# A change to a kernel

A Trainium2 kernel in raw Bass. Each change is traced through the code before it is run; then its result is given, and at the end why.

## The inputs

From the reference program:

~~~python
D_MODEL = 1024
BATCH = 1
SEQ = 256
DEPTH = 2
GRID_W = 64
CTX_LEN = 256
HEAD_DIM = 64
N_HEADS_A = 8
N_KV_A = 2
N_HEADS_B = 8
N_HEADS_C = 8
N_KV_C = 2
MIX_WIDTH = HEAD_DIM * (N_HEADS_A + N_HEADS_B + N_HEADS_C)
Q_BLOCK = 128
NB_ROWS = 8
NB_COLS = 16
WINDOW = 128
ROPE_THETA = 10000.0
EPS = 1e-6
IN_SIZES = (
    N_HEADS_A * HEAD_DIM, N_KV_A * HEAD_DIM, N_KV_A * HEAD_DIM,
    N_HEADS_B * HEAD_DIM, N_HEADS_B * HEAD_DIM, N_HEADS_B * HEAD_DIM,
    N_HEADS_C * HEAD_DIM, N_KV_C * HEAD_DIM, N_KV_C * HEAD_DIM,
    MIX_WIDTH,
)
IN_WIDTH = sum(IN_SIZES)
NSA_HEADS = 8
NSA_KV_GROUPS = 2
NSA_REP = NSA_HEADS // NSA_KV_GROUPS
CMP_LEN = 32
CMP_STRIDE = 16
CMP_HIDDEN = 128
SEL_BLOCK = 64
SEL_TOPK = 16
WINDOW_2 = 512
MOBA_HEADS = 8
MOBA_BLOCK = 256
MOBA_TOPK = 3
D_FF = 2816
NEG = -1e30
TINY = 1e-30
FORCE_BONUS = 1e4
NSA_WIDTH = NSA_HEADS * HEAD_DIM
NSA_KV_WIDTH = NSA_KV_GROUPS * HEAD_DIM
MOBA_WIDTH = MOBA_HEADS * HEAD_DIM
def setup_inputs(seed=0):
    out = dict(first_inputs(seed))
    for name, value in second_inputs(seed + 1).items():
        if name != "x":
            out[name + "_2"] = value
    return out
def setup_inputs(seed=0):
    import zlib
    import numpy as np
    out = dict(_drawn_inputs(seed))
    spreads = {}
    factors = {'q_norm_a': 8.0,
     'k_norm_a': 8.0,
     'rpb_b': 8.0,
     'sink_c': 8.0,
     'ffn1_norm_2': 8.0,
     'mix_norm_2': 8.0,
     'cmpk_pos_2': 8.0,
     'cmpv_pos_2': 12.953,
     'ffn2_norm_2': 8.0,
     'final_norm_2': 31.999}
    for name, (base, spread) in spreads.items():
        noise = np.random.default_rng([zlib.crc32(name.encode()), seed]).standard_normal(out[name].shape)
        drawn = base * np.exp(spread * noise) if base else spread * noise
        out[name] = __import__('jax').numpy.asarray(drawn.astype(out[name].dtype))
    for name, factor in factors.items():
        out[name] = (out[name] * factor).astype(out[name].dtype)
    return out
~~~

## The kernel

This version passes the check below. Parts that the changes do not touch are left out, as marked.

~~~python
from contextlib import ExitStack
from dataclasses import asdict, dataclass
import numpy as np
import concourse.bass as bass
from concourse import mybir
F32 = mybir.dt.float32
F32R = mybir.dt.float32r
ACT = mybir.ActivationFunctionType
ALU = mybir.AluOpType
AX = mybir.AxisListType
P = 128
D = 1024
KT = D // P
T = 256
TT = T // P
HD = 64
# ... lines 17 to 19 left out
GRID_W = 64
NB_ROWS, NB_COLS = 8, 16
assert T // GRID_W <= NB_ROWS
LAYERS = 2
# ... lines 24 to 27 left out
PW = 256
# ... lines 29 to 44 left out
class Stage:
# ... lines 46 to 50 left out
    units: int = 0
# ... lines 52 to 60 left out
COUNTED = ("panels", "steps", "ticks", "units", "groups", "pairs", "turns", "norms", "xtiles", "merges", "cmps", "tiles")
# ... lines 62 to 65 left out
def block1_stages(l):
# ... lines 67 to 70 left out
        of = [token_tiles(m, j, ctx) for j in pairs_of(m)]
# ... lines 72 to 78 left out
    def attn(m):
        ada = ADA_IN[m][2] if ctx else 0
        return Stage("attn" + m, l, panels=ada, ticks=ada,
                     units=24 if ctx else 16, groups=12 if ctx else 8, pairs=8 if ctx else 4)
# ... lines 83 to 87 left out
def block2_stages():
    down = Stage("down1", 0, panels=DOWN_PANELS, steps=4, ticks=DOWN_PANELS + 3)
    return [Stage("up1", 0, panels=FT, steps=FT, ticks=FT), down,
# ... lines 91 to 97 left out
            Stage("attn", 0, panels=2 * D // PW, ticks=2 * D // PW, units=24, groups=12, pairs=8),
# ... lines 99 to 104 left out
    one = {}
    at = dict.fromkeys(COUNTED, 0)
# ... lines 107 to 114 left out
    two = {}
    start = dict(at)
    for s in block2_stages():
        s.at = dict(at)
        two[s.name] = s
# ... lines 120 to 125 left out
def tick_tables():
    of_panel, of_step = {}, {}
    for s in [*ONE.values(), *TWO.values()]:
        p, q, t = s.at["panels"], s.at["steps"], s.at["ticks"]
        if s.name.startswith("down"):
# ... lines 131 to 133 left out
            for i, e in enumerate(DOWN_STEP_ENDS):
                of_step[q + i] = t + ends.index(e) + 1
            assert len(ends) == s.ticks
            continue
# ... lines 138 to 161 left out
def turn_slots(m, nq):
    if m == "B":
        slots = [[], [], [], []]
    elif m == "C":
        slots = [[("q", 2), ("q", 3)], [("k", 0), ("k", 1)], [("q", 0), ("q", 1)], []]
        slots = slots if nq == 4 else [slots[2], slots[1], [], []]
    elif nq == 4:
# ... lines 169 to 186 left out
for _name, _n in (("ones", P), ("sel", 2), ("eps", 1), ("ident", P),
# ... lines 188 to 206 left out
def program(nc, ctx, xin, smallg, small1, small2, consts, rpb, weights, out):
    def sb(name, cols, dt=F32):
        return ctx.enter_context(nc.sbuf_tensor(name, [P, cols], dt))
    def sem(name):
        return ctx.enter_context(nc.semaphore(name))
# ... lines 212 to 246 left out
    psum = ctx.enter_context(nc.psum_tensor("bank", [P, 8 * 512], F32))
    banks = [psum[:, i * 512:(i + 1) * 512] for i in range(8)]
    def const(name, rows=slice(0, P)):
        a, b = CONST[name]
        return cst[rows, a:b]
    ident, ones, eps = const("ident"), const("ones"), const("eps")
# ... lines 253 to 282 left out
    scores, negmax, exped, normed = sem("scores"), sem("negmax"), sem("exped"), sem("probs_normed")
    probT, probT_out, pv = sem("probs_turned"), sem("probs_turned_out"), sem("values_added")
    omul, uhi, usplit = sem("heads_gated"), sem("u_hi_ready"), sem("u_split_ready")
# ... lines 286 to 295 left out
    inv_cols, scale_rows, inva_ready = sem("token_inverses"), sem("token_inverses_over_rows"), sem("latent_inverses_copied")
    pool_tile, q_roped = sem("latents_normed_by_gpsimd"), sem("queries_roped")
    folded, fold_out = sem("column_groups_added"), sem("added_groups_read")
    gate_last, gate_tanh, gate_last_out = sem("gate_last_quarter"), sem("gate_last_tanh"), sem("gate_last_quarter_out")
    x_weighted = sem("residual_weighted")
# ... lines 301 to 306 stand in the diff
        loaded[0]: (0, 16), loaded[1]: (0, 16), gates_in: (16, 0), compress_in[0]: (16, 0), compress_in[1]: (48, 0),
        hi_ready: (2 * (L["panels"] - len(PLAIN)), 4), lo_ready: (2 * (L["panels"] - len(PLAIN)), 4),
        folded: (3, 0), fold_out: (3, 0),
        tick: (L["ticks"], 2), tile_done: (L["tiles"], 0), freed: (L["steps"], 2),
        sqa_ready: (4 * L["norms"], 0), acca_ready: (L["norms"], 0), std_ready: (L["norms"], 0), suma_done: (L["norms"], 0), pool_chain: (2 * (L["norms"] - 1), 0),
# ... lines 312 to 314 left out
        scores: (L["units"], 0), negmax: (L["units"], 0), exped: (L["units"], 0), normed: (L["units"], 0),
        probT: (L["groups"], 0), probT_out: (L["groups"], 0), pv: (L["groups"], 0),
        omul: (L["pairs"], 0), uhi: (L["pairs"], 0), usplit: (L["pairs"], 0), roped: (4, 0),
# ... lines 318 to 325 left out
    def now(s, n):
        if Place.layer is not None:
            n = n + Place.layer * grows[s][0]
        if Place.turn is not None and grows[s][1]:
            n = n + Place.turn * grows[s][1]
        return n
    class Chain:
        def __init__(self, s):
            self.s, self.n = s, 0
        def next(self):
            self.n += 1
            return now(self.s, self.n)
# ... lines 338 to 387 left out
    def step_main(s):
        return psum[:, 1024 * (s % 2):1024 * (s % 2) + 1024].rearrange("p (c t) -> p c t", c=2)[:, :, 0:T]
    def step_rest(s):
        return psum[:, 1024 * (s % 2):1024 * (s % 2) + 1024].rearrange("p (c t) -> p c t", c=2)[:, :, T:2 * T]
# ... lines 392 to 401 left out
    class Unit:
# ... lines 403 to 405 left out
        blocks: list
# ... lines 407 to 409 left out
    class Step:
        units: list
        copies: list
        adds: list
        pair: int
        first: bool
        last: bool
        deferred: list
        cmp: bool = False
# ... lines 419 to 426 left out
        one = bias[:, a:a + T]
# ... lines 428 to 431 left out
        one = bias[:, BIASES:BIASES + P]
# ... lines 433 to 435 left out
    def attention_plan(blk, mixer, with_ctx):
        steps, pairs = [], []
# ... lines 438 to 440 left out
        if blk == 1:
            gqa = mixer != "B"
            def context():
                for p in range(NPAIR):
                    idx = p // 2 if gqa else p
                    units, adds = [], []
                    for e in range(2):
                        h = 2 * p + e
                        keys = k_split(idx, e, 512, T, 2 * T)
                        units.append(Unit([(q_split(p, e, T + qt * P), keys, qt * T, T) for qt in range(TT)],
# ... lines 451 to 456 left out
                    steps.append(Step(units, [(0, 512)], adds, len(pairs), True, True, [(qt, qt * P) for qt in range(TT)]))
# ... lines 458 to 460 left out
            for p in range(NPAIR):
                idx = p // 2 if gqa else p
                for qt in range(TT):
                    units, adds = [], []
                    for e in range(2):
# ... lines 466 to 471 left out
                        units.append(Unit([(q_split(p, e, qt * P), k_split(idx, e, 512, 0, 512), 0, 512)],
# ... lines 473 to 478 left out
                    steps.append(Step(units, [(0, 512)], adds, len(pairs), qt == 0, qt == 1, [(0, qt * P)]))
# ... lines 480 to 483 left out
        for p in range(NPAIR):
            g = p // 2
            for qt in range(TT):
                w = (qt + 1) * P
                units, adds = [], []
                for e in range(2):
                    h = 2 * p + e
                    units.append(Unit([(q_split(p, e, qt * P), k_split(2 * k + g, e, T, 0, w), k * T, w) for k in range(2)],
# ... lines 492 to 500 left out
                steps.append(Step(units, copies, adds, len(pairs), qt == 0, qt == 1, [], cmp=qt == 0))
            pairs.append((p, 0))
        for p in range(NPAIR):
            units, adds = [], []
            for e in range(2):
                units.append(Unit([(q_split(p, e, T + qt * P), k_split(4 + p, e, T, 0, (qt + 1) * P), qt * T, (qt + 1) * P)
# ... lines 507 to 514 left out
            steps.append(Step(units, [(0, T), (T + P, P)], adds, len(pairs), True, True, [(qt, qt * P) for qt in range(TT)]))
# ... lines 516 to 525 left out
        _, _, heads, tiles = head_part(j, wctx)
# ... lines 527 to 533 left out
    def stat(u, field, n):
        a = (u % 8) * 8 + field
        return stats[:, a:a + n]
    def stat2(g, field, n):
        one = stat(2 * g, field, 1)
        return bass.AP(one.tensor, one.offset, [list(one.ap[0]), [8, 2], [1, n]])
# ... lines 540 to 546 stand in the diff
    def turn_bank(b):
        return banks[4 + b % 3]
    def probs(u):
        return work[:, (u % 4) * 512:(u % 4) * 512 + 512]
    def probsT(g):
        return tok[:, PT0 + (g % 2) * 1024:PT0 + (g % 2) * 1024 + 1024]
    def by_head(ap, c, n):
        return ap.rearrange("p (e q) -> p e q", e=2)[:, :, c:c + n]
# ... lines 555 to 574 left out
    def gate_of(blk, pair):
        i, c = pair
        return gates[:, i * 512 + c * T:i * 512 + c * T + T]
    def u_of(part, blk, pair):
        i, c = pair
# ... lines 580 to 584 left out
    def _(sp):
# ... lines 586 to 589 left out
        for n in range(ADA_FIRST):
# ... lines 591 to 594 left out
            for i, part in enumerate(parts):
# ... lines 596 to 608 left out
        for layer in range(LAYERS):
            Place.layer = layer
            first = layer * L["panels"]
            for i, n in enumerate(RAWS):
# ... lines 613 to 616 left out
                sp.dma_start(raw_of(m, 0, PAN), weights[first + m]).then_inc(landed(m)[0], 16)
                if m == cmp0:
                    sp.dma_start(gates[:, 1792:1792 + KT * 32], weights[first + NSA_G][:, 0:KT * 32]).then_inc(gates_in, 16)
                    sp.dma_start(tok[:, 3584:3584 + PAN], weights[first + kv0 + 1]).then_inc(compress_in[0], 16)
                if n == TWO["nsa_q"].at["panels"]:
                    for q0, q1 in ((0, 8), (8, 12), (12, 16)):
                        to = compress_weights(1, q0)
                        to = bass.AP(to.tensor, to.offset, [list(to.ap[0]), [1, (q1 - q0) * P]])
                        sp.dma_start(to, weights[first + kv0 + 3][:, q0 * P:q1 * P]).then_inc(compress_in[1], 16)
# ... lines 626 to 631 left out
    def _(pool):
# ... lines 633 to 640 left out
        chain = Chain(pool_chain)
# ... lines 642 to 689 left out
    def _(act):
        chain = Chain(act_chain)
        Place.layer = Place.turn = None
        def round_half(n, h):
# ... lines 694 to 701 left out
            act.activation(slot_hi(n, a, b), raw_of(n, a, b), ACT.Copy).then_inc(hi_ready, 1)
# ... lines 703 to 716 left out
        def modulate_first(k, n):
            st = ONE["ada", 0]
            def rows(j):
                begin(st.at["steps"] + j)
                r = ROWS0 + (j % 2) * PW
                act.activation(tok[:, r:r + PW], banks[5 + j % 2][:, 0:PW], ACT.Copy).then_inc(freed, 1)
            for t in range(KT // 2):
                rows(2 * t)
                rows(2 * t + 1)
                if t < 2:
                    round_half(n, t)
                for kt in (2 * t, 2 * t + 1):
                    for part, normed in ((0, lat_normed), (1, ctx_normed)):
                        act.wait_ge(normed, kt + 1)
# ... lines 731 to 734 left out
        def second_norm():
# ... lines 736 to 747 left out
            act.activation(inva, banks[5][:, 0:T], ACT.Copy).then_inc(inva_ready, 1)
# ... lines 749 to 764 left out
            act.activation(invb, banks[5][:, 0:T], ACT.Copy).then_inc(invb_ready, 1)
# ... lines 766 to 779 left out
        def attention(blk, mixer, with_ctx, st):
            steps, pairs = attention_plan(blk, mixer, with_ctx)
            g0, p0 = st.at["groups"], st.at["pairs"]
            late = late_gate(mixer, st.layer) if blk == 1 else 0
            sooner = 2 if blk == 1 and mixer == "A" and with_ctx else 0
            for i in range(len(steps) + 6):
                if late and i == 2:
                    act.wait_ge(gate_last, late)
                    w = 2 * T if with_ctx else T
                    act.activation(gates[:, 1536:1536 + w], late_bank(mixer, st.layer)[:, 0:w], ACT.Tanh, scale=0.5).then_inc(gate_tanh, 1)
                for r, slot in enumerate(ADA_SLOTS[mixer] if st.panels and blk == 1 else ()):
                    n, row = st.at["panels"] + r, ADA_ROW[mixer] + r
                    if i == slot + 1:
# ... lines 793 to 795 left out
                        act.activation(cmpw[:, 0:PW], banks[7][:, 0:PW], ACT.Copy).then_inc(row_out, 1)
                j = i - 2
                if 0 <= j < len(steps):
                    g = g0 + j
                    act.wait_ge(probT, now(probT, g + 1))
# ... lines 801 to 807 stand in the diff
                for r, slot in enumerate(ADA_SLOTS[mixer] if st.panels and blk == 1 else ()):
                    if 0 <= i + sooner - slot - 4 < 2:
                        round_half(st.at["panels"] + r + 2, i + sooner - slot - 4)
                if i < len(steps):
                    g = g0 + i
                    for e, un in enumerate(steps[i].units):
                        u = 2 * g + e
                        act.wait_ge(negmax, now(negmax, u + 1))
                        if e == 0 and g >= 2:
                            act.wait_ge(probT, now(probT, g - 1))
                        for k, (c, w, sink, _) in enumerate(un.segs):
# ... lines 819 to 821 left out
                            x = act.activation(probs(u)[:, c:c + w], score_bank(u, st)[:, c:c + w], ACT.Exp, bias=stat(u, k, 1),
                                               scale=1.0 if un.bias is None and un.added is None else -1.0, accum_out=stat(u, 2 + k, 1))
                        x.then_inc(exped, 1)
                for r, slot in enumerate(GATE_SLOTS if blk == 2 else ()):
# ... lines 826 to 828 left out
                if 0 <= j < len(steps) and steps[j].last:
                    pr = steps[j].pair
                    act.wait_ge(omul, now(omul, p0 + pr + 1))
                    act.activation(u_of(ahi, blk, pairs[pr]), gated(p0 + pr), ACT.Copy).then_inc(uhi, 1)
        def turns(b, top, bottom):
            act.wait_ge(turned, now(turned, b + 1))
            act.activation(*top, ACT.Copy)
            act.activation(*bottom, ACT.Copy).then_inc(turn_out, 1)
        def turns_hi(b, dst, scale=1.0):
            act.wait_ge(turned, now(turned, b + 1))
            act.activation(dst, tile4(turn_bank(b)[:, :], dst.shape[1]), ACT.Copy, scale=scale).then_inc(turn_hi, 1)
# ... lines 840 to 843 left out
        for l in range(LAYERS):
# ... lines 845 to 857 left out
            for m in MIX1:
                def qkv(m):
                    st = ONE["qkv" + m, l]
                    s, tiles = st.at["steps"] - 1, st.at["tiles"]
                    for j in range(st.panels):
                        n = st.at["panels"] + j
                        if j in pairs_of(m):
                            round_panel(n + 2)
                            continue
                        s += 1
                        if j - 1 in pairs_of(m):
                            sec = (Q1, K1, V1)[j // 2]
                            last = token_tiles(m, j - 1, wctx) - 1
                            act.wait_ge(freed, s)
                            if m == "B" and j < 4:
                                (hi, _), per, w, scale = near_tiles(j - 1, wctx)
                                for tt in range(last + 1):
                                    act.wait_ge(*((tile_done, tiles + tt + 1) if tt < last else (tick, PANEL_TICK[n])))
                                    act.activation(hi[:, tt * per:(tt + 1) * per, 0:w], tile4(step_banks(s)[tt % 2][:, :], per), ACT.Copy,
                                                   scale=scale).then_inc(near_hi, 1)
                                    if tt % 2:
                                        s += tt < last
                                tiles += last
                                round_panel(n + 2)
                                continue
                            for tt in range(last + 1):
                                act.wait_ge(*((tile_done, tiles + tt + 1) if tt < last else (tick, PANEL_TICK[n])))
                                e = act.activation(tok[:, sec + tt * 512:sec + (tt + 1) * 512], step_banks(s)[tt % 2][:, :], ACT.Copy)
                                if tt % 2:
                                    e.then_inc(freed, 1)
                                    s += tt < last
                            tiles += last
                            round_panel(n + 2)
                            continue
                        late = m == "A" and j == 2
# ... lines 893 to 899 left out
                        for c in range(2 if full else 1):
                            bk = step_banks(s)[c][:, :].rearrange("p (t w) -> p t w", t=2)
                            for a, w, (sec, col) in [(x[2], x[3], (x[0], x[1])) for x in kinds]:
                                dst = tok[:, sec:sec + 2048].rearrange("p (t w) -> p t w", t=4)[:, 2 * c:2 * c + 2, col:col + w]
                                e = act.activation(dst, bk[:, :, a:a + w], ACT.Copy)
# ... lines 905 to 914 left out
                        if late:
# ... lines 916 to 922 left out
                        if late and wctx:
# ... lines 924 to 946 left out
                def wout(m):
                    st = ONE["wout" + m, l]
                    for q in range(4):
                        if m == "C" and wctx:
# ... lines 951 to 957 left out
                            if q == 2:
                                continue
# ... lines 960 to 963 left out
                        elif q % 2:
# ... lines 965 to 1003 left out
        for layer in range(LAYERS):
# ... lines 1005 to 1008 left out
            def up(st, first_hidden):
                s0, n0 = st.at["steps"], st.at["panels"]
                with act.Fori(0, FT // 2) as turn:
# ... lines 1012 to 1014 left out
                    for j in range(2):
# ... lines 1016 to 1019 left out
                        act.activation(tile4(up_rest(j), 2), step_rest(s), ACT.Copy).then_inc(rest_out, 1)
# ... lines 1021 to 1026 left out
                        act.activation(dst, gu[:, T:2 * T], ACT.Copy).then_inc(hhi_ready, 1)
                    Place.turn = None
            def residual_rest(s, factor):
# ... lines 1030 to 1032 left out
                act.activation(tile4(work[:, 2048:2560], 2), step_rest(s), ACT.Copy, scale=factor).then_inc(rest2_out, 1)
            def down(st, next_weight):
                last = st.name == "down2" and layer == LAYERS - 1
                if last:
                    act.activation(warm[:, :], eps, ACT.Sqrt)
                for n in range(DOWN_PANELS):
                    if not last or n + 2 < DOWN_PANELS:
                        round_half(st.at["panels"] + n + 2, 0)
                    for j, e in enumerate(DOWN_STEP_ENDS):
                        if (e - 1) // NB == n:
                            if j < RESTS:
                                residual_rest(st.at["steps"] + j, 0.5)
                            if last:
                                continue
                            act.wait_ge(freed, now(freed, st.at["steps"] + j + 1))
                            norm_hi(next_weight, (2 * j, 2 * j + 1))
                    if not last or n + 2 < DOWN_PANELS:
# ... lines 1050 to 1056 left out
            q0, kv0, m0 = (TWO[x].at["panels"] for x in ("nsa_q", "nsa_kv", "moba_qkv"))
            round_panel(q0)
            begin(s)
            act.wait_ge(rcol_turned, now(rcol_turned, 1))
            act.activation(rcol[:, :], banks[7][:, T:T + 4:2], ACT.Copy).then_inc(rcol_ready, 1)
# ... lines 1062 to 1068 left out
            act.activation(gate_rows, step_banks(s)[0], ACT.Copy).then_inc(freed, 1)
            round_panel(q0 + 1)
            def tokens(name, c):
# ... lines 1072 to 1077 left out
                for tt in range(TT):
                    act.wait_ge(*((tick, now(tick, PANEL_TICK[n])) if tt else (tile_done, now(tile_done, st.at["tiles"] + c + 1))))
# ... lines 1080 to 1082 left out
                    elif name == "nsa_kv":
# ... lines 1084 to 1090 left out
            def compress_out(j):
                s = TWO["nsa_kv"].at["steps"] + 2 * j + 1
                begin(s)
                act.activation(compress_rows(j), step_banks(s)[0][:, 0:P], ACT.Copy).then_inc(freed, 1)
# ... lines 1095 to 1127 left out
            act.activation(kct[0:32, 0:HD], banks[7][0:32, 0:HD], ACT.Copy).then_inc(cm_act, 1)
# ... lines 1129 to 1140 left out
            act.activation(cmp_keys_part(0, 1), cmp_keys_from(1), ACT.Copy).then_inc(cm_act, 1)
# ... lines 1142 to 1152 left out
            act.activation(pcT, banks[7][:, 0:T], ACT.Copy).then_inc(cm_act, 1)
# ... lines 1154 to 1158 left out
            for j in range(4):
# ... lines 1160 to 1165 left out
                act.activation(ahi[:, H2 + 2048 + j * 512:H2 + 2048 + (j + 1) * 512],
                               work[:, (j % 2) * 1024 + 512:(j % 2) * 1024 + 1024], ACT.Copy).then_inc(mhi_ready, 1)
# ... lines 1168 to 1187 left out
    def _(dve):
# ... lines 1189 to 1207 left out
        def weighted_rope_tables():
            a = NSMALL1 + SMALL1["qn"][0]
            for to, name, first in zip(rope_q, ("cos1", "sin1", "nsin1"), (0, 0, HALF)):
                to, table = tile4(to, TT), tile4(const(name), TT)
# ... lines 1212 to 1215 left out
        def second_norm(k):
            st = ONE["wout" + MIX1[-1], 0]
            n = st.at["panels"] + 3
            def normed(kt):
# ... lines 1220 to 1277 left out
        def modulate_first(k, n):
# ... lines 1279 to 1291 left out
            for t in range(KT // 2):
                pair_modulation(t)
                for kt in (2 * t, 2 * t + 1):
                    for part, normed in ((0, lat_normed), (1, ctx_normed)):
                        a = kt * 2 + part
                        dve.scalar_tensor_tensor(x_first(kt)[:, part * T:(part + 1) * T], x_of(kt, part * T, (part + 1) * T),
                                                 moda[:, a:a + 1], inv[part], ALU.mult, ALU.mult).then_inc(normed, 1)
# ... lines 1299 to 1338 left out
        def attention(blk, mixer, with_ctx, st):
            steps, pairs = attention_plan(blk, mixer, with_ctx)
            g0, p0 = st.at["groups"], st.at["pairs"]
            late = late_gate(mixer, st.layer) if blk == 1 else 0
# ... lines 1343 to 1348 left out
            for i in range(len(steps) + 6):
# ... lines 1350 to 1356 left out
                if far_tail and j == len(steps) - 2:
                    y = gated(p0 + steps[j].pair)
                    dve.wait_ge(last_inverse, 1)
                    dve.wait_ge(usplit, p0 + steps[j].pair - 1)
                    dve.wait_ge(gate_last_out, late)
                    dve.scalar_tensor_tensor(y, out_bank[:, T:2 * T], 0.5, gate_of(1, pairs[-1]), ALU.mult,
                                             ALU.mult).then_inc(last_weighed, 1)
                if far_tail and j == len(steps) - 1:
                    dve.wait_ge(pv, now(pv, g0 + j + 1))
                    dve.wait_ge(last_weighed, 1)
                    dve.tensor_tensor(y, out_bank[:, 0:T], y, ALU.mult).then_inc(omul, 1)
                elif 0 <= j < len(steps) and steps[j].last:
                    pr = steps[j].pair
                    dve.wait_ge(pv, now(pv, g0 + j + 1))
                    if p0 + pr - 1 >= 1:
                        dve.wait_ge(usplit, now(usplit, p0 + pr - 1))
                    y = gated(p0 + pr)
                    if late and pairs[pr][0] == NPAIR - 1:
                        dve.wait_ge(gate_last_out, late)
# ... lines 1376 to 1384 left out
                    m.then_inc(omul, 1)
# ... lines 1386 to 1391 left out
                if 0 <= j < len(steps) and not steps[j].deferred:
                    for e, un in enumerate(steps[j].units):
# ... lines 1394 to 1404 left out
                        m.then_inc(normed, 1)
# ... lines 1406 to 1413 left out
                for e in range(2 if i < len(steps) else 0):
                    un, u = steps[i].units[e], 2 * (g0 + i) + e
# ... lines 1416 to 1448 left out
                if late and i == 2:
                    dve.wait_ge(gate_tanh, late)
                    w = 2 * T if with_ctx else T
                    g = gates[:, 1536:1536 + w]
                    dve.scalar_tensor_tensor(g, g, 1.0, late_bank(mixer, st.layer)[:, 0:w], ALU.add, ALU.mult).then_inc(gate_last_out, 1)
                j = i - 1
                if 0 <= j < len(steps) and steps[j].deferred:
                    g, un = g0 + j, steps[j].units[0]
# ... lines 1457 to 1465 left out
                    o.then_inc(normed, 2)
                j = i - 5
                if 0 <= j < len(steps) and steps[j].last:
                    pr = steps[j].pair
                    dve.wait_ge(uhi, now(uhi, p0 + pr + 1))
# ... lines 1471 to 1514 left out
        def rope(src, dst, heads, cos, sin, nsin, rows=P, dup=False):
# ... lines 1516 to 1535 left out
        for l in range(LAYERS):
# ... lines 1537 to 1621 left out
            def qkv(m):
                st = ONE["qkv" + m, l]
                for j in range(st.panels):
                    n = st.at["panels"] + j + 2
                    late = m == "A" and j == 2
# ... lines 1627 to 1663 left out
            def wout(m):
# ... lines 1665 to 1671 left out
                for q in range(4):
                    s = st.at["steps"] + q
                    if m == "C" and wctx:
                        if q >= 2:
                            dve.wait_ge(last_latents, q - 1)
                            residual_c(q, 0).then_inc(lat_done, 1)
                            continue
# ... lines 1679 to 1683 left out
                        continue
# ... lines 1685 to 1726 left out
        for layer in range(LAYERS):
# ... lines 1728 to 1764 left out
            def down(st, rests, k, weight):
                n = 0
                last = st.name == "down2" and layer == LAYERS - 1
                for j in range(4):
                    while (n + 1) * NB < DOWN_STEP_ENDS[j]:
                        if not last or n + 2 < DOWN_PANELS:
# ... lines 1771 to 1774 left out
                    if j and not last:
                        norm_lo(k, weight, j - 1)
                    if j and last:
# ... lines 1778 to 1786 left out
                if last:
# ... lines 1788 to 1795 left out
            def rotate(tt, what):
# ... lines 1797 to 1800 left out
                elif what == "nsa_k":
# ... lines 1802 to 1807 left out
            q0, kv0, m0 = (TWO[x].at["panels"] for x in ("nsa_q", "nsa_kv", "moba_qkv"))
            sq0, skv0, s0 = (TWO[x].at["steps"] for x in ("nsa_q", "nsa_kv", "moba_qkv"))
            split_panel(q0)
# ... lines 1811 to 1817 left out
            split_panel(q0 + 1)
# ... lines 1819 to 1839 left out
            rope(kct[0:32, 0:HD], kct[0:32, P:2 * P], 1, *[const(x)[0:32] for x in ("cosc", "sinc", "nsinc")], rows=32, dup=True)
# ... lines 1841 to 1881 left out
            g0 = tile4(gT[:, :], 2).rearrange("p q (h b) -> p q h b", b=3)[:, :, :, 0]
            dve.tensor_tensor(tile4(cstat[:, 0:16], 2), tile4(cstat[:, 0:16], 2), g0, ALU.mult).then_inc(dve_chain, 1)
# ... lines 1884 to 1895 left out
            for j in range(4):
# ... lines 1897 to 1901 left out
                for branch, m in enumerate((m1, m2)):
# ... lines 1903 to 1932 left out
        for j in range(3):
            dve.tensor_tensor(x_pair(j), x_pair(j), bcast(banks[5][:, 0:T], 1, 2), ALU.mult).then_inc(x_done, 1)
        for kt in (KT - 2, KT - 1):
            m = dve.scalar_tensor_tensor(x_of(kt), x_of(kt), smg[:, 8 + kt:9 + kt], banks[5][:, 0:T], ALU.mult, ALU.mult)
        m.then_inc(x_done, 1)
# ... lines 1938 to 1943 stand in the diff
            return pe.matmul(dst, wlo_, xhi_, start=False, stop=stop, skip_group_check=True)
        def mm2(bank, whi_, wlo_, xhi_, start, stop):
            pe.matmul(bank.rearrange("p (c t) -> p c t", c=2), whi_, with_rest(xhi_), start=start, stop=False, skip_group_check=True)
            return pe.matmul(bank[:, 0:T], wlo_, xhi_, start=False, stop=stop, skip_group_check=True)
        def need(n, half):
# ... lines 1949 to 1954 left out
        def feature_major(n, dst, m, rhs, blocks=range(NB), inputs=None, begins=True, ends=True):
            bl = list(blocks)
# ... lines 1957 to 1970 left out
        def feature_major_rest(n, bank, m, rhs, inputs=None, blocks=range(NB)):
            for b in blocks:
# ... lines 1973 to 1978 left out
        def token_major(n, dst, blk, tt, width=PW, inputs=None, tiles=range(KT), fresh=True):
# ... lines 1980 to 2005 left out
        def token_half(n, half, banks_of, blk, s, done=(), near=None):
            for quarter in range(2):
                for tt, bank in enumerate(banks_of):
                    if half + quarter == 0 and tt in done:
                        continue
# ... lines 2011 to 2028 left out
        def warming(n, bank=banks[5], source=work[:, 2048:2560]):
            for _ in range(n):
                pe.matmul(bank[:, 0:T], ones, source[:, 0:T], start=True, stop=True, skip_group_check=True)
        def to_columns(rows, dst):
            for e in range(2):
                o = pe.matmul(dst[:, 2 * e:2 * e + 2], rows[:, e * P:(e + 1) * P], const("sel"),
# ... lines 2035 to 2043 left out
        def token_sums(bank, squares, ready, steps, done=None):
# ... lines 2045 to 2052 left out
        def over_rows_of_tokens(bank, part):
            pe.wait_ge(inv_cols, part + 1)
            for tt in range(TT):
                one = cstat[:, 4 * part + 2 * tt:4 * part + 2 * tt + 1]
                col = bass.AP(one.tensor, one.offset, [list(one.ap[0]), [0, P]])
                o = pe.transpose(bank[:, tt * P:(tt + 1) * P], col, ident)
# ... lines 2059 to 2072 left out
        def turn(b, blocks):
            if b - 2 >= 1:
                pe.wait_ge(turn_out, now(turn_out, b - 2))
            for k, src in enumerate(blocks):
                o = pe.transpose(turn_bank(b)[:, k * P:(k + 1) * P], src, ident)
            o.then_inc(turned, 1)
        def attention(blk, mixer, with_ctx, st, ahead):
            steps, pairs = attention_plan(blk, mixer, with_ctx)
# ... lines 2081 to 2086 stand in the diff
                    if i < 2:
                        pe.wait_ge(freed, now(freed, st.at["steps"] - 1 + i))
                    if g >= 2:
                        pe.wait_ge(exped, now(exped, 2 * g - 2))
                    if blk == 1 and i == 4 and late_part(mixer, st.layer):
                        turned_all = ONE["turn" + mixer, st.layer]
                        pe.wait_ge(turn_out, turned_all.at["turns"] + turned_all.turns)
                    units = steps[i].units
                    masks = units[0].masks
                    for k in range(len(units[0].parts)):
                        for a, b in ((0, 0), (0, 1), (1, 0)):
                            for e in range(2):
                                q, keys, c, w = units[e].parts[k]
                                o = pe.matmul(score_bank(2 * g + e, st)[:, c:c + w], q[a], keys[b], start=k + a + b == 0, stop=a == 1,
                                              skip_group_check=True)
                                if a == 1 and k == len(units[0].parts) - 1 and not masks:
                                    o.then_inc(scores, 1)
                    for k, (c, n, pick, rows) in enumerate(masks):
                        for e in range(2):
                            o = pe.matmul(score_bank(2 * g + e, st)[:, c:c + n], rounded(e, pick, P), rounded(e, rows, n),
# ... lines 2107 to 2109 left out
                if late and i == 1:
                    last_gate(mixer, st.layer)
                j = i - 2
                if blk == 2 and j == 0:
                    pe.wait_ge(turn_out, now(turn_out, TWO["turn_moba"].at["turns"] + 2 * TT))
                if 0 <= j < len(steps):
                    g = g0 + j
                    if g >= 1:
                        pe.wait_ge(probT_out, now(probT_out, g))
                    for e, un in enumerate(steps[j].units):
                        if steps[j].deferred:
# ... lines 2121 to 2129 stand in the diff
                for r, slot in enumerate(ADA_SLOTS[mixer] if st.panels and blk == 1 else ()):
                    row = ADA_ROW[mixer] + r
                    if i == slot + 2:
                        pe.wait_ge(row_out, row + 1)
                        c = MOD_COLS + 4 * row
                        to_columns(cmpw[:, 0:PW], banks[7][:, c:c + 4]).then_inc(row_turned, 1)
                j = i - 3
                if blk == 2 and i == len(steps) + 2:
# ... lines 2138 to 2153 stand in the diff
                        pe.matmul(out_bank[:, 0:T], vblk[:, pr * P:(pr + 1) * P], pcT, start=True, stop=False,
                                  skip_group_check=True)
                    for k, (e, v, c, n, q0, start) in enumerate(step.adds):
                        o = pe.matmul(out_bank[e * HD:(e + 1) * HD, q0:q0 + n], v, probsT(g)[:, c:c + n],
                                      start=start, stop=k >= len(step.adds) - 2, skip_group_check=True)
                    o.then_inc(pv, 1)
                if far_tail and j == len(steps) - 2:
                    g = g0 + len(steps) - 1
                    pe.wait_ge(normed, 2 * g + 2)
                    pe.transpose(out_bank[:, T + P:2 * T], inverse_rows(blk, g, 0), ident).then_inc(last_inverse, 1)
                if blk == 1 and i >= len(steps):
                    ahead(i - len(steps))
                for r, slot in enumerate(ADA_SLOTS[mixer] if st.panels and blk == 1 else ()):
# ... lines 2167 to 2185 left out
        for l in range(LAYERS):
# ... lines 2187 to 2223 left out
            def qkv(m):
                st = ONE["qkv" + m, l]
                s = st.at["steps"] - 1
                for j in range(st.panels):
                    n = st.at["panels"] + j
                    if j in pairs_of(m):
                        tiles = token_tiles(m, j, wctx)
                        pair = [step_banks(s + 1 + tt // 2)[tt % 2] for tt in range(tiles)]
                        near = near_tiles(j, wctx)[1:3] if m == "B" and j < 4 else None
                        token_half(n, 0, pair, 1, s + 1, done=(0, 1) if j == 0 else (), near=near)
                        token_half(n + 1, 1, pair, 1, s + 1, near=near)
                        s += tiles // 2
                        continue
                    if j - 1 in pairs_of(m):
                        continue
                    s += 1
                    if m == "A" and j == 0 and wctx:
                        continue
# ... lines 2242 to 2244 left out
                    if m == "A" and j == 0:
                        for kt in range(KT):
# ... lines 2247 to 2254 left out
                            for tt, d in enumerate(dst):
                                xh, xl = (act_x(x, 1, kt, tt * P, (tt + 1) * P) for x in (ahi, alo))
                                o = mm3(d, xh, xl, wh, wl, kt == 0 and tt % 2 == 0, kt == KT - 1)
                    else:
                        for tt, d in enumerate(dst):
# ... lines 2260 to 2263 left out
            def qkv_ahead(m, k):
# ... lines 2265 to 2267 left out
                for tt in tiles:
                    if tt == 0:
                        take(s)
                    if m == "B":
                        feature_quarter(st.at["panels"], 0, 0, step_banks(s)[tt], tt, *near_tiles(0, wctx)[1:3])
                        continue
# ... lines 2274 to 2280 left out
            def gate(m):
# ... lines 2282 to 2284 left out
                for j in range(2):
                    n, s = st.at["panels"] + j, st.at["steps"] + j
                    take(s)
                    for c in range(1 if j and late_gate(m, l) and not late_part(m, l) else 2):
                        split = j == 1 and (wctx or m == "A" and c == 1)
                        to = late_bank(m, l) if c and late_part(m, l) and j else step_banks(s)[c]
                        o = feature_major(n, to[:, 0:w], c,
# ... lines 2292 to 2298 left out
                        if slots[2 * j + c] and b == ONE["turn" + m, l].at["turns"]:
# ... lines 2300 to 2302 left out
                            if ONE["attn" + m, l].at["pairs"] >= 1:
                                pe.wait_ge(omul, now(omul, ONE["attn" + m, l].at["pairs"]))
# ... lines 2305 to 2309 left out
                        if split and late_part(m, l):
                            feature_major(n, to[:, 0:w], c,
                                          lambda b: (act_x(ahi, 1, b, 0, w), act_x(alo, 1, b, 0, w)),
                                          range(4, 6), begins=False, ends=False)
                        elif split:
                            feature_major(n, to[:, 0:w], c,
# ... lines 2316 to 2324 left out
            def wout_tile(kt, halves, done=()):
                st, at = ONE["woutC", l], ONE["attnC", l]
                for c in halves:
                    if c in done:
                        continue
# ... lines 2330 to 2369 left out
            def wout(m):
# ... lines 2371 to 2377 left out
                for j in range(2):
                    n = st.at["panels"] + j
                    for c in range(2):
                        if m == "C" and j == 0:
                            continue
                        s = st.at["steps"] + 2 * j + c
                        take(s)
                        if m == "C" and wctx and j == 1:
                            if c == 0:
                                wout_last_tiles(n)
                            continue
# ... lines 2389 to 2412 left out
        for layer in range(LAYERS):
# ... lines 2414 to 2417 left out
            def up_turn(st, k, sums):
                for j in range(2):
                    n, s = st.at["panels"] + j, st.at["steps"] + j
                    take(s)
                    late = sums is norm_both
                    turn = 4 if late else 6
                    for blocks in (range(0, turn), range(turn, NB)) if j == 0 else (range(NB),):
                        for c in range(2):
                            o = feature_major_rest(n, step_banks(s)[c], c, lambda b: act_x(ahi, 2, b, 0, T),
                                                   inputs=(x_split, 8 * k, 1) if j == 0 and c == 0 else None, blocks=blocks)
                            if sums is not None and j == 0 and (c, blocks[0]) == ((1, turn) if late else (0 if sums is norm_last else 1, 0)):
# ... lines 2429 to 2460 left out
            def tok_panels(name, width=PW, which=None):
                st = TWO[name]
                for j in range(st.panels) if which is None else (which,):
                    n, s = st.at["panels"] + j, st.at["steps"] + j
                    take(s)
                    first = name == "cmp_kv"
# ... lines 2467 to 2543 left out
            pe.transpose(banks[7][:, 0:P], kct[:, P:2 * P], ident).then_inc(cm_pe, 1)
# ... lines 2545 to 2616 left out
def columns(w, c0, width=PW):
    k = w.shape[0] // P
    return w[:, c0:c0 + width].reshape(k, P, width).transpose(1, 0, 2).reshape(P, k * width)
def weight_stream(a):
# ... lines 2621 to 2629 left out
    def pair(w, c0):
# ... lines 2631 to 2633 left out
    at = {"A": (0, hb, 0), "B": (768, 1280, 1), "C": (2304, 2816, 2)}
# ... lines 2635 to 2671 left out
    for l in range(LAYERS):
        w_in = a["w_in_2"][l]
        def ffn(which):
# ... lines 2675 to 2678 left out
            blocks = np.concatenate([columns(wd, m * PW) for m in range(D // PW)], 1)
# ... lines 2680 to 2711 left out
    def put(name, v, rows=P):
# ... lines 2713 to 2751 left out
def bias_tiles(rpb):
    t = np.arange(T)
    row, col = t // GRID_W, t % GRID_W
    dr = row[None, :] - row[:, None] + NB_ROWS - 1
    dc = np.clip(col[None, :] - col[:, None] + NB_COLS - 1, 0, 2 * NB_COLS - 2)
    tiles = rpb.reshape(LAYERS * NH, 2 * NB_ROWS - 1, 2 * NB_COLS - 1)[:, dr, dc]
    first = np.clip(col - NB_COLS // 2, 0, GRID_W - NB_COLS)
    tiles = np.where((col[None, :] >= first[:, None]) & (col[None, :] < first[:, None] + NB_COLS), tiles, NEG)
    tiles = tiles.reshape(LAYERS * NPAIR, 2, TT, P, T).transpose(0, 2, 3, 1, 4)
    return tiles.reshape(LAYERS * NPAIR * TT, P, 2 * T)
def small_tiles(a):
    s1 = np.zeros((P, LAYERS, NSMALL1), np.float32)
    s2 = np.zeros((P, LAYERS, NSMALL2), np.float32)
    for l in range(LAYERS):
# ... lines 2766 to 2772 left out
        for k, x in enumerate(("cmpk_pos_2", "cmpv_pos_2")):
            p0 = SMALL2["pos"][0] + 16 * k
# ... lines 2775 to 2783 left out
    both = np.concatenate([a["x"][0].T.reshape(KT, P, T), a["ctx"][0].T.reshape(KT, P, T)], 2)
# ... lines 2785 to 2795 left out
~~~

## The check

Each version is built for the chip and then run in the instruction-level simulator with its race detector on. The run must end, and the outputs must be finite and agree with the reference within bounds. A version can fail by a data race, a semaphore race, a deadlock, NaN or inf, wrong values, a read of memory that it has not written, or a refusal by the build. The simulator fills memory that was never written with NaN and refuses most reads of bytes that still belong to an earlier tile.

## Change 1, to the kernel above

~~~diff
--- before.py
+++ after.py
@@ -301,6 +301,7 @@
     x_done = sem("residual_done")
     last_inverse, last_weighed = sem("far_last_inverses_turned"), sem("far_last_gate_weighed")
     dve_chain, act_chain = sem("dve_chain"), sem("act_chain")
+    half_spread = sem("inverses_turned_by_half")
     stored = sem("stored")
     L = PER_LAYER
     grows = {
@@ -540,7 +541,14 @@
     def inverse_rows(blk, g, k):
         a = (K1, M2 + 1536)[blk - 1] + (g % 4) * 2 * P + k * P
         return tok[:, a:a + P]
-    prob_banks = psum[:, 4 * 512:6 * 512]
+    def prob_half(h, c):
+        return banks[4 + h][:, c // 2:c // 2 + HD]
+    def turned_from(c, n):
+        x = psum[:, 4 * 512:6 * 512].rearrange("p (h e x) -> p h e x", h=2, e=2)[:, :, :, c // 2:(c + n) // 2]
+        return x.rearrange("p h e (b q) -> p h e b q", q=HD)
+    def turned_to(g, c, n):
+        x = probsT(g).rearrange("p (e x) -> p e x", e=2)[:, :, c:c + n]
+        return x.rearrange("p e (b h q) -> p h e b q", h=2, q=HD)
     out_bank = banks[6]
     def late_bank(m, l):
         return banks[7 if late_part(m, l) else 6]
@@ -801,7 +809,13 @@
                     if g >= 2:
                         act.wait_ge(pv, now(pv, g - 1))
                     for c, n in steps[j].copies:
-                        o = act.activation(by_head(probsT(g), c, n), by_head(prob_banks, c, n), ACT.Copy)
+                        to, turned_in = turned_to(g, c, n), turned_from(c, n)
+                        if n == 512:
+                            o = act.activation(to.rearrange("p h e b q -> p h (e b) q"),
+                                               turned_in.rearrange("p h e b q -> p h (e b) q"), ACT.Copy)
+                            continue
+                        for b in range(n // P):
+                            o = act.activation(to[:, :, :, b, :], turned_in[:, :, :, b, :], ACT.Copy)
                     o.then_inc(probT_out, 1)
                 if blk == 1 and 3 <= i + sooner < 5:
                     round_half(ONE["gate" + mixer, st.layer].at["panels"] + 3, i + sooner - 3)
@@ -1938,6 +1952,7 @@
     @block.tensor
     def _(pe):
         Place.layer = Place.turn = None
+        halves = Chain(half_spread)
         def mm3(dst, whi_, wlo_, xhi_, xlo_, start, stop):
             pe.matmul(dst, whi_, xhi_, start=start, stop=False, skip_group_check=True)
             pe.matmul(dst, whi_, xlo_, start=False, stop=False, skip_group_check=True)
@@ -2081,6 +2096,25 @@
             g0, p0 = st.at["groups"], st.at["pairs"]
             late = late_gate(mixer, st.layer) if blk == 1 else 0
             far_tail = blk == 1 and mixer == "C" and not with_ctx
+            def turn_probs(g, e, c, d, h):
+                rows = slice(h * HD, (h + 1) * HD)
+                return pe.transpose(prob_half(h, e * 512 + d), probs(2 * g + e)[rows, c:c + P], ident[rows, h * HD:(h + 1) * HD])
+            def out_bank_free(j):
+                if late and j == 0:
+                    pe.wait_ge(gate_last_out, late)
+                if steps[j].first and p0 + steps[j].pair >= 1:
+                    pe.wait_ge(omul, now(omul, p0 + steps[j].pair))
+                if steps[j].deferred:
+                    pe.wait_ge(normed, now(normed, 2 * (g0 + j) + 2))
+            def spread(j, h):
+                rows = slice(h * HD, (h + 1) * HD)
+                for k, q0 in steps[j].deferred:
+                    a = T + q0 + h * HD
+                    o = pe.transpose(out_bank[:, a:a + HD], inverse_rows(blk, g0 + j, k)[rows], ident[rows, h * HD:(h + 1) * HD])
+                return o
+            def whole_spread(j, k):
+                q0 = T + steps[j].deferred[k][1]
+                pe.transpose(out_bank[:, q0:q0 + P], inverse_rows(blk, g0 + j, k), ident)
             for i in range(len(steps) + 3):
                 if i < len(steps):
                     g = g0 + i
@@ -2121,9 +2155,19 @@
                             pe.wait_ge(exped, now(exped, 2 * g + e + 1))
                         else:
                             pe.wait_ge(normed, now(normed, 2 * g + e + 1))
+                        if e and i >= 3 and steps[i - 3].deferred:
+                            out_bank_free(i - 3)
+                            if halves.n:
+                                pe.wait_ge(half_spread, halves.n)
+                            spread(i - 3, 0).then_inc(half_spread, 1)
                         for c, d in un.blocks:
-                            o = pe.transpose(prob_banks[:, e * 512 + d:e * 512 + d + P], probs(2 * g + e)[:, c:c + P], ident)
+                            turn_probs(g, e, c, d, 0)
+                            o = turn_probs(g, e, c, d, 1)
                     o.then_inc(probT, 1)
+                    if i >= 3 and steps[i - 3].deferred:
+                        pe.wait_ge(half_spread, halves.n + 1)
+                        spread(i - 3, 1).then_inc(half_spread, 1)
+                        halves.n += 2
                 for r, slot in enumerate(GATE_SLOTS if blk == 2 else ()):
                     if i == slot and i < len(steps) + 2:
                         branch_gate(st, r)
@@ -2138,16 +2182,12 @@
                     ahead(2)
                 if 0 <= j < len(steps):
                     g, step = g0 + j, steps[j]
-                    if late and j == 0:
-                        pe.wait_ge(gate_last_out, late)
-                    if step.first and p0 + step.pair >= 1:
-                        pe.wait_ge(omul, now(omul, p0 + step.pair))
                     if far_tail and j == len(steps) - 1:
                         pe.wait_ge(last_weighed, 1)
-                    elif step.deferred:
-                        pe.wait_ge(normed, now(normed, 2 * g + 2))
-                        for k, q0 in step.deferred:
-                            pe.transpose(out_bank[:, T + q0:T + q0 + P], inverse_rows(blk, g, k), ident)
+                    elif not (step.deferred and i < len(steps) + 2):
+                        out_bank_free(j)
+                        for k in range(len(step.deferred)):
+                            whole_spread(j, k)
                     pe.wait_ge(probT_out, now(probT_out, g + 1))
                     if step.cmp:
                         pr = pairs[step.pair][0]
~~~

### Trace

1. The hunks, in order.
- Hunk 1 adds semaphore `half_spread`, with no entry in `grows`.
- Hunk 2 replaces `prob_banks` by `prob_half` (bank 4+h, 64 columns), `turned_from` (banks 4 and 5) and `turned_to` (`probsT(g)`).
- Hunk 3 changes the ScalarE copy from banks 4 and 5 into `probsT(g)`.
- Hunk 4 adds `halves = Chain(half_spread)` on TensorE.
- Hunk 5 adds `turn_probs`, `out_bank_free`, `spread` and `whole_spread` (banks 4, 5, 6; `gate_last_out`, `omul`, `normed`).
- Hunk 6 splits each probability transpose into two 64-row halves and places `spread` halves into bank 6 around them.
- Hunk 7 moves the waits before the value matmuls into `out_bank_free` and keeps the whole spread for the last step.

2. Layout in PSUM. `prob_half(h, e*512+d)` starts at column `e*256 + d/2` of bank 4+h. For e=0, d=0,128,256,384 the columns are 0, 64, 128, 192; for e=1 they are 256 to 448, ending at 512. The input `probs(u)[rows, c:c+P]` is [64,128], so the output is [128,64], the shape of `prob_half`. The identity block `ident[rows, h*HD:(h+1)*HD]` is diagonal and starts on the same partition as the data, 0 or 64. `turned_from` splits 1024 columns as h=2, e=2, x=256, so element (h,e,x) is column `h*512 + e*256 + x`, which matches the writer. `turned_to` puts block b, half h, query q at `c + b*128 + h*64 + q` inside head e, the position the old copy gave query row `h*64+q`. The contents of `probsT(g)` are unchanged.

3. The copies. For n=512 the merge `(e b)` needs e step = 4 × b step: destination 512 = 4×128, source 256 = 4×64. Both merge, leaving three free dims. For the MoBA copies `(0, T)` and `(T+P, P)`: b=0,1 read x 0:128, and c=384 reads x 192:256, which `d=384` writes. The MoBA and NSA `blocks` and NSA `copies` lines are left out; the mapping c → c/2 is the same on both sides for any multiple of 128, so coverage carries over. `probT_out` stays on the last copy.

4. Do the two row tiles share a bank among the probability transposes? The Trainium skill, PSUM page, states that TensorE writes from different row tiles must not reach one bank at once and that software has to order them. Rows 0:64 go to bank 4, rows 64:128 to bank 5, so these pairs are apart. Against ScalarE, `pe.wait_ge(probT_out, now(probT_out, g))` still precedes all of them, and ScalarE waits `probT` g+1. `probT` sits on the last h=1 transpose; the Trainium skill, TensorE page, states matmuls end in program order, so the h=0 writes are covered.

5. Counting `half_spread`. `halves.n` is used raw, not through `now`, so the missing `grows` entry is never looked up; `next()` is not called. First use: n=0, no wait, `spread(.,0)` gives 1, wait ≥1, `spread(.,1)` gives 2, n=2. Second use: wait ≥2, 3, wait ≥3, 4. Each increment after the first is preceded by a wait for the previous value, so one increment meets each wait. The layer loops printed on TensorE are Python loops, so the count runs on across layers and blocks. The e=1 branch and the closing branch share the condition `i >= 3 and steps[i-3].deferred`, and every step has two units.

6. Is every deferred step spread once? The new spread of step i-3 runs inside `0 <= i-2 < len(steps)`, that is i < len+2. Hunk 7 skips the whole spread exactly when `step.deferred and i < len(steps)+2`. With len=12: i=3 spreads step 0 by halves, i=13 step 10, and i=14 takes the whole spread for step 11. With `far_tail` (len=8) step 7 at i=10 takes the first branch as before, and `out_bank_free(7)` is skipped; its `late` wait needs j=0 and its `omul` wait needs `first`, false for qt=1, so nothing is lost. Step 6 is spread at i=9 into columns 256:384, and the tail transpose writes 384:512 later in the same trip. Columns: q0=0 gives 256:320 and 320:384, q0=128 gives 384:448 and 448:512, the range of the old writes.

7. Row tiles inside bank 6. `spread(.,0)` and `spread(.,1)` are separated by the wait for n+1. After `spread(.,1)` (rows 64:128) the next bank 6 writes are the value matmuls of the same trip, with `probsT(g)` on 128 partitions, with no wait on `half_spread`. Before `spread(.,0)` come the value matmuls of step i-4. These are full-row matmuls, a different tiling mode from the 64-row transposes, in program order and at disjoint columns (0:T against T:2T). The collision described is between row tiles of one tiling mode; the old order also had spread then adds in queue order. Between two half tiles across trips, `spread(.,1)` then the next `spread(.,0)`, the wait `halves.n` gives the order. A `whole_spread` follows a `spread(.,1)` only with full-row matmuls between them.

8. Written bits. The spreads still precede the value matmuls of their own step, and follow those of the step before, so the sequence of bank 6 writes is as before except in count and for whatever lies between hunk 6 and hunk 7. For qt=1 the spread clears the bits after qt=0 is finished, and qt=1 adds start at their own columns. Steps with `cmp` have empty `deferred` and take the old path, `out_bank_free(j)` then the `pcT` matmul.

9. Readers of bank 6 against the earlier write. `out_bank_free(i-3)` moves with the spread: `omul` ≥ p0+pair covers VectorE's read of the previous pair, `gate_last_out` covers the late gate in bank 6 or 7, and `normed` ≥ 2g+2 covers the inverse rows. For qt=1 steps no VectorE read of bank 6 lies between the two steps of a pair. In block 1 `ahead` runs at i ≥ len on `step_banks`, banks 0 to 3 by `step_main`; `ahead(2)` is at i=len+2, where no half spread runs. `branch_gate` and `to_columns` lie between the new and old positions; the latter writes bank 7, and the body of the former is left out.

10. Can the earlier waits deadlock? At trip i the waits now stand before the e=1 transposes and so before `probT` g(i-2)+1. `omul` for the pair ending at step i-4 needs `pv` of step i-4, issued at trip i-1, and `usplit` of two pairs back, which needs `uhi`. ScalarE issues `uhi` for step j at its trip j+lag after waiting `probT` of step trip-2; the lag line is left out, but VectorE's `j = i - 5` bounds it. For single-step pairs, `omul` of step i-4 needs `usplit` of step i-6, at VectorE trip i-1, and `uhi` at ScalarE trip at most i-1, which needs only `probT` of step i-3, issued at trip i-1. Is VectorE's `usplit` of step i-6 ahead of `omul` of step i-4? The old wait needed the same `omul` in the same trip, so that order holds. Before it VectorE may need `exped` of step up to i-1; ScalarE at trip i-1 or earlier needs `probT` of i-3 only. If `omul` of step i-4 is at VectorE trip i, it stands at the head of that trip and needs trips up to i-1 alone. `gate_last_out` comes at trip 2 on both engines, and `normed` of step i-3 at VectorE trip i-2. No cycle passes through `probT` of step i-2.

11. Weighing. Layout, counts and waits close. The riskiest access is the pair of half-row transposes into bank 6, closed by `pe.wait_ge(half_spread, halves.n + 1)` and `pe.wait_ge(half_spread, halves.n)`. The remaining possible fault is a bank conflict flagged between `spread(.,1)` and the following full-row matmul, ahead of a build refusal of the 64-row fp32 transpose. The version is expected to pass.

Verdict before the run: it passes the check (chance of passing: 66 in 100).

### Result

The version passed the check. It also gave the right result on a Trainium2 chip.

## Why change 1 passed

A near version failed with a data race:

~~~text
PsumBankConflict: PSUM bank conflict (core 0): PE WRITE(bank) and the earlier PE WRITE(bank) both use PSUM bank 6, partitions 0-31, and nothing orders them: the earlier instruction is PE instruction #567 and engine PE is only synchronized with PE instructions through #536. PSUM collision: two Tensor Engine matmuls from different row tiles (stationary operands at SBUF partitions 0 and 64, tiling mode 64x128) write the same PSUM bank quadrant (partitions 0-127 and 0-127) without ordering. The PE array runs different row tiles of one tiling mode concurrently; on trn2 this is NRT error 1004 (PSUM_COLLISION) at 4 or more fp32 columns per matmul and silently wrong sums at 1-2 columns.
[cut]
~~~

From that version to this one (the hunks that bear on the fault; one other is left out):

~~~diff
--- before.py
+++ after.py
@@ -302,4 +302,5 @@
     last_inverse, last_weighed = sem("far_last_inverses_turned"), sem("far_last_gate_weighed")
     dve_chain, act_chain = sem("dve_chain"), sem("act_chain")
+    half_spread = sem("inverses_turned_by_half")
     stored = sem("stored")
     L = PER_LAYER
@@ -1952,4 +1953,5 @@
     def _(pe):
         Place.layer = Place.turn = None
+        halves = Chain(half_spread)
         def mm3(dst, whi_, wlo_, xhi_, xlo_, start, stop):
             pe.matmul(dst, whi_, xhi_, start=start, stop=False, skip_group_check=True)
@@ -2105,7 +2107,10 @@
                 if steps[j].deferred:
                     pe.wait_ge(normed, now(normed, 2 * (g0 + j) + 2))
-            def spread(j, k, h):
-                rows, q0 = slice(h * HD, (h + 1) * HD), T + steps[j].deferred[k][1] + h * HD
-                pe.transpose(out_bank[:, q0:q0 + HD], inverse_rows(blk, g0 + j, k)[rows], ident[rows, h * HD:(h + 1) * HD])
+            def spread(j, h):
+                rows = slice(h * HD, (h + 1) * HD)
+                for k, q0 in steps[j].deferred:
+                    a = T + q0 + h * HD
+                    o = pe.transpose(out_bank[:, a:a + HD], inverse_rows(blk, g0 + j, k)[rows], ident[rows, h * HD:(h + 1) * HD])
+                return o
             def whole_spread(j, k):
                 q0 = T + steps[j].deferred[k][1]
@@ -2153,21 +2156,17 @@
                         else:
                             pe.wait_ge(normed, now(normed, 2 * g + e + 1))
-                        for k, (c, d) in enumerate(un.blocks):
-                            last = k - len(un.blocks) + held if e else -1
-                            if last < 0:
-                                o = turn_probs(g, e, c, d, 0)
-                            else:
-                                if last == 0:
-                                    out_bank_free(i - 3)
-                                spread(i - 3, last, 0)
+                        if e and i >= 3 and steps[i - 3].deferred:
+                            out_bank_free(i - 3)
+                            if halves.n:
+                                pe.wait_ge(half_spread, halves.n)
+                            spread(i - 3, 0).then_inc(half_spread, 1)
+                        for c, d in un.blocks:
+                            turn_probs(g, e, c, d, 0)
                             o = turn_probs(g, e, c, d, 1)
-                    for k in range(held):
-                        c, d = steps[j].units[1].blocks[k - held]
-                        o = turn_probs(g, 1, c, d, 0)
-                        if k == held - 1:
-                            o.then_inc(probT, 1)
-                        spread(i - 3, k, 1)
-                    if not held:
-                        o.then_inc(probT, 1)
+                    o.then_inc(probT, 1)
+                    if i >= 3 and steps[i - 3].deferred:
+                        pe.wait_ge(half_spread, halves.n + 1)
+                        spread(i - 3, 1).then_inc(half_spread, 1)
+                        halves.n += 2
                 for r, slot in enumerate(GATE_SLOTS if blk == 2 else ()):
                     if i == slot and i < len(steps) + 2:
~~~

The weak place was bank 6, which now receives 64-row transposes from two row tiles: `spread(., 0)` from SBUF partitions 0:64 and `spread(., 1)` from 64:128. The rule comes from the Trainium skill, PSUM page, and from the message, which agree: two row tiles of one tiling mode may not write one bank × quadrant unordered, and program order does not count.

The near version issued `spread(i - 3, last, 0)` among the `turn_probs` calls and later `spread(i - 3, k, 1)`, with no TensorE wait between them. The message fits: bank 6, stationary operands at partitions 0 and 64, mode 64x128, PE synchronized only through #536 while the earlier write is #567. The printed part names no source line; the pair is likely `spread(i - 3, last, 0)` and `spread(i - 3, k, 1)`.

The passing version keeps the same 64-row transposes into `out_bank`. `spread(i - 3, 0).then_inc(half_spread, 1)` followed by `pe.wait_ge(half_spread, halves.n + 1)` orders half 0 before half 1, and `pe.wait_ge(half_spread, halves.n)` orders half 1 before the next half 0. The counts run 1, 2, then 3, 4, each increment after the first behind a wait for the value before it. A version with only one of the two waits: not run. The `turn_probs` halves need no wait, since `prob_half` sends them to banks 4 and 5.

The trace in hindsight. Step 7 decided it, with the count in step 5: it named both `half_spread` waits, which the near version lacks. One sentence of step 9 is false: under `far_tail` VectorE does read bank 6 between the two steps of the last pair, in `dve.scalar_tensor_tensor(y, out_bank[:, T:2 * T], 0.5, ...)`. That read is still ordered before the last step's value matmuls by `pe.wait_ge(last_weighed, 1)`, which the change keeps, so the verdict does not depend on it.

The run settles the doubts of step 11: the build accepted the 64-row fp32 transposes, and no conflict was raised between `spread(., 1)` and the following full-row matmuls. It also ended, which settles step 10.

Resting on left-out lines: step 3 (`blocks`, `copies`), step 8 (the `start` flags in `adds`), step 9 (`branch_gate`, `ahead`, VectorE's reads of bank 6) and step 10 (the trip lags on ScalarE and VectorE). Step 7's exemption for different tiling modes leaned on the PSUM page's wording; the message words the rule the same way.

To carry over. When a 128-row TensorE transpose or matmul is split into row halves, list the PSUM bank that each half writes. Halves of one tiling mode that share a bank × quadrant need a TensorE wait that covers the earlier half, or an explicit drain, before the other, in both directions across loop trips; halves in separate banks need none.
